# A change to a kernel

A Trainium2 kernel in raw Bass. Each change is traced through the code before it is run; then its result is given, and at the end why.

## The inputs

From the reference program:

~~~python
D_MODEL = 1024
BATCH = 1
SEQ = 256
DEPTH = 1
DEC_BATCH = 1
DEC_SEQ = 2048
PAST_LEN = 128
ATT_HEADS = 8
KV_HEADS = 2
HEAD_DIM = 64
GQA_GROUP = ATT_HEADS // KV_HEADS
ATT_W = ATT_HEADS * HEAD_DIM
WINDOW = 128
BLOCK = 128
N_BUCKETS = 32
MAX_DIST = 128
HY_CH = D_MODEL - ATT_W
SHORT_K = 3
FILTER_HIDDEN = 64
N_BANDS = 16
POS_DIM = 1 + 2 * N_BANDS
FAST_DECAY_PCT = 0.3
SLOW_DECAY_PCT = 1.5
DECAY_TARGET = 1e-2
IN_W = 3 * HY_CH + (ATT_HEADS + 2 * KV_HEADS) * HEAD_DIM
D_FF = -(-8 * D_MODEL // (3 * 256)) * 256
EPS = 1e-6
kernel_name = "hymba_style_hyena_window_gqa_encoder"
_drawn_inputs = setup_inputs
def setup_inputs(seed: int = 0) -> dict:
    key = jax.random.key(seed)
    ks = jax.random.split(key, 24)
    nrm = lambda k, shape, s: jax.random.normal(k, shape, jnp.float32) * s
    return {
        "x_prompt": nrm(ks[0], (BATCH, SEQ, D_MODEL), 1.0),
        "x_sample": nrm(ks[1], (DEC_BATCH, DEC_SEQ, D_MODEL), 1.0),
        "norm1": 1.0 + nrm(ks[2], (DEPTH, D_MODEL), 0.02),
        "w_in": nrm(ks[3], (DEPTH, D_MODEL, IN_W), D_MODEL ** -0.5),
        "conv_w": nrm(ks[4], (DEPTH, SHORT_K, 3 * HY_CH), SHORT_K ** -0.5),
        "conv_b": nrm(ks[5], (DEPTH, 3 * HY_CH), 0.02),
        "f_w1": nrm(ks[6], (DEPTH, POS_DIM, FILTER_HIDDEN), POS_DIM ** -0.5),
        "f_b1": nrm(ks[7], (DEPTH, FILTER_HIDDEN), 0.02),
        "f_freq": 1.0 + nrm(ks[8], (DEPTH, FILTER_HIDDEN), 0.02),
        "f_w2": nrm(ks[9], (DEPTH, FILTER_HIDDEN, FILTER_HIDDEN), FILTER_HIDDEN ** -0.5),
        "f_b2": nrm(ks[10], (DEPTH, FILTER_HIDDEN), 0.02),
        "f_w3": nrm(ks[11], (DEPTH, FILTER_HIDDEN, 2 * HY_CH), FILTER_HIDDEN ** -0.5),
        "hy_skip": nrm(ks[12], (DEPTH, HY_CH), 1.0),
        "q_gain": 1.0 + nrm(ks[13], (DEPTH, HEAD_DIM), 0.02),
        "k_gain": 1.0 + nrm(ks[14], (DEPTH, HEAD_DIM), 0.02),
        "sink": nrm(ks[15], (DEPTH, ATT_HEADS), 0.5),
        "rel_bias": nrm(ks[16], (N_BUCKETS, ATT_HEADS), 0.5),
        "hy_gain": 1.0 + nrm(ks[17], (DEPTH, HY_CH), 0.02),
        "at_gain": 1.0 + nrm(ks[18], (DEPTH, ATT_W), 0.02),
        "w_out": nrm(ks[19], (DEPTH, D_MODEL, D_MODEL), D_MODEL ** -0.5),
        "norm2": 1.0 + nrm(ks[20], (DEPTH, D_MODEL), 0.02),
        "w_gate_up": nrm(ks[21], (DEPTH, D_MODEL, 2 * D_FF), D_MODEL ** -0.5),
        "w_down": nrm(ks[22], (DEPTH, D_FF, D_MODEL), D_FF ** -0.5),
    }
def setup_inputs(seed=0):
    import zlib
    import numpy as np
    out = dict(_drawn_inputs(seed))
    spreads = {}
    factors = {'conv_b': 3.008,
     'f_b1': 3.137,
     'f_freq': 5.406,
     'f_b2': 2.736,
     'q_gain': 5.386,
     'k_gain': 5.625,
     'sink': 8.0,
     'hy_gain': 5.013,
     'at_gain': 5.449,
     'norm2': 5.226}
    for name, (base, spread) in spreads.items():
        noise = np.random.default_rng([zlib.crc32(name.encode()), seed]).standard_normal(out[name].shape)
        drawn = base * np.exp(spread * noise) if base else spread * noise
        out[name] = __import__('jax').numpy.asarray(drawn.astype(out[name].dtype))
    for name, factor in factors.items():
        out[name] = (out[name] * factor).astype(out[name].dtype)
    return out
~~~

## The kernel

This version passes the check below. Parts that the changes do not touch are left out, as marked.

~~~python
import math
from contextlib import ExitStack
import concourse.bass as bass
from concourse import mybir
P = 128
D = 1024
KT = D // P
LS, LP = 2048, 256
T = LS + LP
NTT = T // P
CH = 384
NCH = T // CH
HY = 512
CT = HY // P
HEADS, KVH, HD = 8, 2, 64
FF = 2816
FT = FF // P
N1, N2 = 128, 16
NOCT = P // 8
# ... lines 20 to 38 left out
    def sb(self, name, shape, dt=F32):
        return self.ctx.enter_context(self.nc.sbuf_tensor(f"{self.tag}_{name}", shape, dt))
    def ps(self, name, shape):
        return self.ctx.enter_context(self.nc.psum_tensor(f"{self.tag}_{name}", shape, F32))
    def sem(self, name):
        if self.spare:
            return self.spare.pop()
        self.own.append(self.ctx.enter_context(self.nc.semaphore(f"{self.tag}_{name}")))
        return self.own[-1]
# ... lines 48 to 61 left out
def triple(pe, out, still, moving, start, stop, goes_on=False):
    pe.matmul(out, still[0], moving[0], start=start, stop=False, skip_group_check=goes_on)
    pe.matmul(out, still[0], moving[1], start=False, stop=False, skip_group_check=goes_on)
    return pe.matmul(out, still[1], moving[0], start=False, stop=stop, skip_group_check=goes_on)
# ... lines 66 to 81 left out
class Place:
    def __init__(self, nc, tag, base):
        self.nc, self.tag, self.end = nc, tag, base
    def sb(self, name, shape, dt=F32):
        size = 4 * math.prod(shape[1:]) if dt != BF16 else 2 * math.prod(shape[1:])
        held = self.nc.alloc_sbuf_tensor_at(f"{self.tag}_{name}", shape, dt, offset=self.end)
        self.end += (size + 31) // 32 * 32
        return held
def front(nc, ctx, early, x, w_in, norm1, conv, gains, block_ones, ident_in, z, f_w1, f_w2, f_w3, f_cols, skip, decay, fwd, inv, p_fwd, p_inv, dft16,
# ... lines 91 to 94 left out
    HT = T // 2
# ... lines 96 to 158 left out
    def course(now, norm_rows, weights, turn, u_turn, first_half, second_half, evict):
# ... lines 160 to 170 left out
        for r in range(ROUNDS):
            end = units_of(r) - 1
# ... lines 173 to 182 left out
            for i in range(units_of(r)):
# ... lines 184 to 212 left out
                if i == end and r == ROUNDS - 1:
                    yield
                if i < end or r == ROUNDS - 1:
# ... lines 216 to 220 left out
    pr = Place(nc, "pr", SB0)
# ... lines 222 to 228 left out
    gbc_at = pr.end
# ... lines 230 to 236 left out
    cx_at = pr.end
    cx = pr.sb("cx", [P, 2, 2, CH + 2])
    ust_at = pr.end
    ust = pr.sb("ust", [P, 2, 3, P])
    g16 = pr.sb("g16", [P, 3, 2, P], F32R)
    fi = Place(nc, "fi", pr.end)
# ... lines 243 to 262 left out
    fs = Place(nc, "fs", pr.end)
    sa = fs.sb("a", [P, 2, 4, HY])
    sahi = fs.sb("ahi", [P, 2, 4, HY], F32R)
    salo = fs.sb("alo", [P, 2, 4, HY], F32R)
    sout = fs.sb("out", [P, 2, 2, HY])
    ur = Place(nc, "ur", fs.end)
# ... lines 269 to 271 left out
    uhi = ur.sb("uhi", [P, 2, HY], F32R)
    ulo = ur.sb("ulo", [P, 2, HY], F32R)
    ptable = ur.sb("ptable", [P, 2, 2, 2 * LP], F32R)
    qe = Place(nc, "pr", ur.end)
    oc = qe.sb("oc", [P, 2, CH])
# ... lines 277 to 294 stand in the diff
    ir = Place(nc, "ir", pr.end)
    iz = ir.sb("z", [P, 2, 2, HY])
    zhi = ir.sb("zhi", [P, 2, 2, HY], F32R)
    zlo = ir.sb("zlo", [P, 2, 2, HY], F32R)
    itab = ir.sb("table", [P, 2, 2, 2, P], F32R)
    rows_at = ir.end
    rows = ir.sb("rows", [P, 2, HY])
    bias = ir.sb("bias", [P, HEADS, CH])
    bias_end = ir.end
    kept_on = Place(nc, "am", qp.end)
    early_q = kept_on.sb("q", [P, HEADS, P])
    early_k = kept_on.sb("kk", [P, 2, 2, 2, T // 3], F32R)
    br = Place(nc, "br", qe.end - 4 * 2 * 2 * CH - 16928)
# ... lines 308 to 312 left out
    kvst = [Place(nc, "pr", at).sb(name, [P, 2, CH], F32R) for name, at in (("kvst_a", ust_at), ("kvst_b", gbc_at))]
    t_in, t_summed, t_out = r.sems("t_in", 2), r.sem("t_summed"), r.sems("t_out", 2)
    TP, TB = 28, 3
    blocks = Place(nc, "tw", 221408).sb("blocks", [P, TB, 4, P])
# ... lines 317 to 322 left out
    gen = held.ps("gen", [P, 4, 512])
# ... lines 324 to 345 left out
    g_in, a_in, a_high, a_low = f.dma_sem("g_in"), f.sems("a_in", 4), f.sem("a_high"), f.sem("a_low")
    eighths, out_a, out_v, k_stored = f.sem("eighths"), f.sem("out_a"), f.sem("out_v"), f.dma_sems("k_stored", 2)
    y = Room(nc, ctx, "hy")
    us_in, ut_in, ptable_in, pinv_in = y.sems("us_in", 2), y.dma_sems("ut_in", 2), y.dma_sem("ptable_in"), y.dma_sem("pinv_in")
    u_high, u_low, u_spectral, uo_re, uo_im = (y.sem(n) for n in ("u_high", "u_low", "u_spectral", "uo_re", "uo_im"))
    uo_stored, zo_stored, rows_stored = y.dma_sems("uo_stored", 2), y.dma_sems("zo_stored", 2), y.dma_sems("rows_stored", 2)
# ... lines 352 to 357 stand in the diff
    kv_stored = y.dma_sems("kv_stored", 2)
    masked, hot_in, row_sum, row_copied, row_out, fallen_in, flipped, bias_out = (
        y.sem(n) for n in ("masked", "hot_in", "row_sum", "row_copied", "row_out", "fallen_in", "flipped", "bias_out"))
    handed_on, q_first, k_first = y.sem("handed_on"), y.sem("q_first"), y.dma_sem("k_first")
    free_again = f.own + [*us_in, u_high, u_low, u_spectral, uo_re, uo_im, *ha_in, *hk_in, ha_high, ha_low, h_spectral, y_summed, y_high,
# ... lines 363 to 368 left out
        return xs[:, (GT * rd + j) % 5, 512 * h:512 * h + 512].rearrange("p (k c) -> p k c", k=4)
    mlp = gen[0:64, 0:3, 0:CH]
    NJ = NOCT + 2
    def whole(w):
# ... lines 373 to 378 stand in the diff
             first_u, u_step, product_step, return_step, first_z, z_step, eighth_parts, z_parts, opening):
        while now[0] < 2:
            yield
        wave(0, 0)
# ... lines 383 to 418 left out
        for t in range(NOCT):
# ... lines 420 to 432 left out
        for j in range(NJ + 2):
            if j < NJ:
# ... lines 435 to 452 left out
    def sync(sp, opening):
# ... lines 454 to 466 left out
        def bring_w(n):
# ... lines 468 to 474 left out
            for col, size, to in pieces if len(pieces) > 1 else ():
                sp.dma_start(raw[:, n % 2, :, to:to + size], w_in[:, :, col:col + size]).then_inc(raw_in[n % 2], 16)
        def constants():
            for dst, src in ((cw[:], conv), (gq[:], gains), (ones[:], block_ones)):
                sp.dma_start(dst, src).then_inc(consts, 16)
            for dst, src in ((zt[:], z), (w1[:], f_w1), (w2[:], f_w2), (cols[:], f_cols), (w3in[0:64, 0], f_w3[:, 0:HY]),
                             (w3in[0:64, 1], f_w3[:, HY:2 * HY]), (w3in[64:128, 1], f_w3[:, HY:2 * HY])):
                sp.dma_start(dst, src).then_inc(f_consts, 16)
# ... lines 483 to 504 left out
        def store(rd, i, c):
            g = rd - NG
            to = CH * (2 * g + c)
            if is_hyena(rd, i):
                k = x0_tile(i)
                sp.wait_ge(hyena_out, hyena_number(rd, i, c) + 1)
                for a0, a1, o in kept(rd, c):
                    sp.dma_start(x0_dram[k, :, to + a0:to + a1], cx[:, k % 2, c, a0 + o:a1 + o]).then_inc(x0_out[k % 2][c], 16)
            elif i < 6:
                m = query_number(rd, i, c)
                sp.wait_ge(normed, m + 1)
                sp.dma_start(qk_dram[i - 2, :, to:to + CH], oc[:, m % 2, :]).then_inc(q_out[m % 2], 16)
            elif i == 6:
                sp.wait_ge(k_low, 2 * g + c + 1)
                sp.dma_start(k2_dram[:, :, to:to + CH].rearrange("b p c -> p b c"), kvst[c][:].bitcast(F32)).then_inc(kv_stored[c], 16)
# ... lines 520 to 523 left out
        def bring_blocks(m):
# ... lines 525 to 529 left out
            for i in range(2):
                src = w_down[:, 2 * n + i, :].rearrange("p (h c) -> p h c", h=2)[:, :, o:o + P]
                sp.dma_start(blocks[:, m % TB, 2 * i:2 * i + 2], src).then_inc(t_in[m % 2], 16)
# ... lines 533 to 574 left out
        def eighth(t, c):
            if 2 * t + c + 4 < 2 * NOCT:
                bring_a(2 * t + c + 4)
        def bring_u(t):
            if t >= 2:
                sp.wait_ge(u_low, t - 1)
            src = u_samples[t] if t < N2 else u_rows[t * P:(t + 1) * P, :]
            sp.dma_start(us[:, t % 2, :], src).then_inc(us_in[t % 2], 16)
        def first_u():
            for s in range(2):
                sp.wait_ge(u_stored[s], 16 * NU // 2)
            bring_u(0)
# ... lines 587 to 602 stand in the diff
                for s in range(2):
                    sp.wait_ge(k_stored[s], 8 * NOCT)
                bring_k(0)
                bring_k(1)
        def product_step(j):
# ... lines 608 to 610 left out
            elif 2 <= j < NOCT:
                bring_octet(j)
        def return_step(j):
            if -1 <= j < NJ - 3:
                bring_k(j + 3)
        def bring_z(t):
            if t >= 2:
# ... lines 618 to 625 stand in the diff
            if t + 2 < N2:
                bring_z(t + 2)
            if t == 0:
                sp.wait_ge(masked, 1)
                sp.dma_start(brow[0:32, :], rel_bias).then_inc(hot_in, 16)
# ... lines 631 to 659 left out
    def gpsimd(pool, opening):
# ... lines 661 to 672 left out
        def evict(rd, i, c):
            if rd < NG:
                sum_blocks(event(rd, i, c) - 2)
            if rd < NG and i % 2:
                n = CH + 2 if split_chunk(rd, c) else CH
                pool.wait_ge(hyena_out, hyena_number(rd, i, c) + 1)
                pool.tensor_tensor(cx[:, 1, c, 0:n], cx[:, 0, c, 0:n], cx[:, 1, c, 0:n], ALU.mult).then_inc(gated, 1)
        def wave(half, layer):
            if half == 0:
                if layer == 0:
                    pool.wait_ge(f_consts, 16 * 7)
                    pool.wait_ge(x_low, 8)
                    pool.tensor_tensor(w3[0:64, 0, :], w3in[0:64, 0, :], w3in[0:64, 1, :], ALU.add).then_inc(w3_sum, 1)
                    pool.tensor_tensor(w3[0:64, 1, :], w3in[0:64, 0, :], w3in[0:64, 1, :], ALU.subtract).then_inc(w3_sum, 1)
                    pool.tensor_scalar(w3[64:128, 0, :], w3in[64:128, 1, :], -1.0, None, ALU.mult).then_inc(w3_sum, 1)
# ... lines 688 to 691 left out
        def bring_table(t):
            if t < N2:
                pool.dma_start(table[:, t % 2].rearrange("p a b -> p (a b)"), fwd[t]).then_inc(table_in[t % 2], 16)
            else:
                k, n = (t - N2) // 2, t % 2
                for c in range(2):
                    o = c * LP + k * P
                    pool.dma_start(table[:, n, :, c * P:(c + 1) * P], p_fwd[:, n, :, o:o + P]).then_inc(table_in[n], 16)
        def store_part(w):
            pool.wait_ge(copied_a, w + 1)
            pool.wait_ge(copied_v, w + 1)
            if w < 2 * N2:
                dst = f_dram[w // 2, :, w % 2 * 2 * HY:(w % 2 + 1) * 2 * HY]
            else:
                dst = kp_dram[w - 2 * N2]
            pool.dma_start(dst, out[:, w % 2].rearrange("p a c -> p (a c)")).then_inc(stored[w % 2], 16)
# ... lines 708 to 721 left out
        def store_k(t):
            pool.wait_ge(out_a, t + 1)
            pool.wait_ge(out_v, t + 1)
            pool.dma_start(k_dram[t], sout[:, t % 2].rearrange("p a c -> p (a c)")).then_inc(k_stored[t % 2], 16)
        def eighth(t, c):
# ... lines 727 to 730 left out
            if t == 2:
                bring_ut(0)
                bring_ut(1)
                pool.dma_start(ptable[:], p_fwd).then_inc(ptable_in, 16)
        def bring_ut(t):
            pool.dma_start(ut[:, t % 2].rearrange("p a b -> p (a b)"), fwd[t]).then_inc(ut_in[t % 2], 16)
        def first_u():
            store_k(NOCT - 1)
        def store_u(t):
            pool.wait_ge(uo_re, t + 1)
            pool.wait_ge(uo_im, t + 1)
            pool.dma_start(a_dram[t], uo[:, t % 2].rearrange("p q c -> p (q c)")).then_inc(uo_stored[t % 2], 16)
        def u_step(t):
            if t + 2 < N2:
# ... lines 745 to 759 stand in the diff
        def store_z(o):
# ... lines 761 to 768 stand in the diff
            store_z(NJ - 2)
            bring_itab(0)
            bring_itab(1)
        def store_y(t):
# ... lines 773 to 791 left out
        pool.dma_start(g16[:], dft16).then_inc(g_in, 16)
# ... lines 793 to 796 left out
    def tensor(pe, opening):
# ... lines 798 to 807 left out
        def idle_turns(n):
            zeros = out[:, 0, 0, :].bitcast(BF16)
            for _ in range(n):
                pe.matmul(gen[:, 3, 0:CH], zeros[:, 0:P], zeros[:, P:P + CH], start=True, stop=True)
# ... lines 812 to 892 left out
        def wave(half, layer):
# ... lines 894 to 900 left out
            for c in range(3):
                a = slice(HT * half + CH * c, HT * half + CH * c + CH)
                last = pe.matmul(mlp[:, c, :], w2[:] if layer else w1[:], arg[:, a] if layer else zt[:, a], start=True, stop=True)
            last.then_inc(hidden, 1)
        def transform(w):
# ... lines 906 to 909 left out
            for c in range(2):
                if w:
                    pe.wait_ge((copied_a, copied_v)[c], w)
                o = slice(c * P, (c + 1) * P)
                triple(pe, gen[:, 2 + c, :], (table[:, t % 2, 0, o], table[:, t % 2, 1, o]),
                       (hhi[:, t % 2, w % 2], hlo[:, t % 2, w % 2]), True, True).then_inc(spectral, 1)
        def made_step(t):
            if 2 <= t < N2 + 2:
                transform(2 * (t - 2))
            if t < NTT:
# ... lines 920 to 925 left out
                for d in range(2):
                    last = triple(pe, gen[:, d, :], (fhi[:, t % 2], flo[:, t % 2]), (w3hi[:, d], w3lo[:, d]), True, True)
# ... lines 928 to 931 left out
        def prompt(k):
            pe.wait_ge(h_low, NTT)
            for c in range(2):
                pe.wait_ge((copied_a, copied_v)[c], 2 * N2 + k)
                for n in range(2):
                    pe.wait_ge(table_in[n], 16 * (N2 // 2) + 32 * (k + 1))
                    o = slice(c * P, (c + 1) * P)
                    last = triple(pe, gen[:, 2 + c, :], (table[:, n, 0, o], table[:, n, 1, o]), (hhi[:, n, c], hlo[:, n, c]), n == 0, n == 1)
                last.then_inc(spectral, 1)
        def eighth(t, c):
            if t == 0:
                pe.wait_ge(g_in, 16)
# ... lines 944 to 948 left out
            for n, (m, q) in enumerate((((0, 0), (2, 1)), ((1, 2), (0, 3)))[c]):
                last = triple(pe, gen[:, 2 * (t % 2) + c, :], (g16[:, m, 0], g16[:, m, 1]), (sahi[:, t % 2, q], salo[:, t % 2, q]), n == 0, n == 1)
            last.then_inc(eighths, 1)
        def u_step(t):
            if t < 2:
                pe.wait_ge(out_a, NOCT - 1 + t)
                pe.wait_ge(out_v, NOCT - 1 + t)
            pe.wait_ge(ut_in[t % 2], 16 * (t // 2) + 16)
            pe.wait_ge(u_low, t + 1)
            for c in range(2):
                if t >= 2:
                    pe.wait_ge((uo_re, uo_im)[c], t - 1)
                o = slice(c * P, (c + 1) * P)
                triple(pe, gen[:, 2 * (t % 2) + c, :], (ut[:, t % 2, 0, o], ut[:, t % 2, 1, o]), (uhi[:, t % 2], ulo[:, t % 2]), True, True).then_inc(u_spectral, 1)
        def product_step(j):
            if j == 0:
                pe.wait_ge(ptable_in, 16)
                pe.wait_ge(u_low, NTT)
                pe.wait_ge(uo_re, N2)
# ... lines 968 to 984 stand in the diff
                return
            pe.wait_ge(y_low, j + 1)
            if j == 0:
                pe.wait_ge(pinv_in, 16)
# ... lines 989 to 1006 stand in the diff
            if t >= 2:
                pe.wait_ge(rows_copied, t - 1)
            for c in range(2):
                last = triple(pe, gen[:, t % 2, :], (itab[:, t % 2, 0, c], itab[:, t % 2, 1, c]), (zhi[:, t % 2, c, :], zlo[:, t % 2, c, :]), c == 0, c == 1)
            last.then_inc(inverse_done, 1)
            if t == 2:
                pe.wait_ge(hot_in, 32)
                pe.matmul(gen[0:HEADS, 2, :], brow[:], hot[:], start=True, stop=True).then_inc(row_sum, 1)
            if 6 <= t < 6 + HEADS:
                turn_bias(t - 6)
        def turn_bias(n):
# ... lines 1018 to 1022 left out
            pe.matmul(gen[:, 2 + n % 2, 0:CH], fl[:], fallen[:, n, :], start=True, stop=True).then_inc(flipped, 1)
# ... lines 1024 to 1030 left out
    def scalar(act, opening):
        def norm(n):
# ... lines 1033 to 1039 left out
            act.activation(stat[:, n % 2, 1:2], stat[:, n % 2, 0:1], ACT.Sqrt, scale=1.0 / D, bias=eps[:]).then_inc(rooted, 1)
        def weights(n):
# ... lines 1042 to 1044 left out
            act.copy(whi[:, n % 2], raw[:, n % 2]).then_inc(w_high, 1)
        def turn(rd, j):
            q = turn_number(rd, j)
            if rd and j < 2:
                act.wait_ge(unit_done, 2 * first_unit(rd) - 1)
                if j == 0 and rd != NG:
                    act.copy(xhi[:, :, 0:1], xhi[:, :, GT * P:GT * P + 1].bitcast(F32)).then_inc(edge_high, 1)
# ... lines 1052 to 1056 left out
            elif j < GT:
                for h in range(2):
                    act.wait_ge(x_turned, 2 * q + h + 1)
                    act.copy(xs[:, n % 5, 512 * h:512 * h + 512], turned[:, h, :]).then_inc(x_copied, 1)
            for h in range(2):
# ... lines 1062 to 1067 left out
                if j == GT:
                    act.copy(xhi[:, 4 * h:4 * h + 4, GT * P + 1:GT * P + 2], got[:, :, 0:1]).then_inc(x_high, 1)
                else:
                    act.copy(xhi[:, 4 * h:4 * h + 4, place(rd, j):place(rd, j) + P], got).then_inc(x_high, 1)
        def u_turn(e):
            was = v_event(e - 3)
            if was is not None:
# ... lines 1075 to 1077 left out
                act.copy(v_part(kvst[c], 0), turned[:, c, 0:CH].rearrange("p (j g c) -> p j g c", j=3, g=2)).then_inc(v_high, 1)
# ... lines 1079 to 1084 left out
            act.copy(ust[:, m % 2], turned[:, m % 2, 0:CH].rearrange("p (j c) -> p j c", j=3)).then_inc(u_copied, 1)
        def root(m):
# ... lines 1087 to 1089 left out
            act.activation(rt[:, m % 2, :], turned[:, m % 2, 0:CH], ACT.Sqrt, scale=1.0 / HD, bias=eps[:]).then_inc(roots, 1)
        def evict(rd, i, c):
            act.wait_ge(unit_done, event(rd, i, c) + 1)
            if is_hyena(rd, i):
                n = CH + 2 if split_chunk(rd, c) else CH
                if rd < NG:
                    typ, k, m = i % 2, i // 2, 8 * rd + i // 2 * 2 + c
                    w, to = cw[:, typ, k, :], cx[:, typ, c, 0:n]
                    if m >= 2:
                        act.wait_ge((gated, u_turned)[typ], m - 1)
                else:
                    k = x0_tile(i)
                    w, to = cw[:, 2, k, :], cx[:, k % 2, c, 0:n]
# ... lines 1103 to 1108 left out
                act.activation(to, acc[:, c, 1:1 + n], ACT.Identity, bias=w[:, 3:4], scale=w[:, 1:2]).then_inc(centred, 1)
                return
            m, j = query_number(rd, i, c), other_number(rd, i, c)
            if j == 0:
                for s in range(2):
                    act.wait_ge(k_stored[s], 8 * NOCT)
                act.wait_ge(eighths, 2 * NOCT)
            if i == 7:
                sums_out(act)
                dst = vc[:, c, :]
                if rd > NG:
                    act.wait_ge(v_turned, 2 * (rd - NG) - 1 + c)
            else:
                dst = qc[:, m % 3, :]
# ... lines 1123 to 1127 left out
            if i < 7:
# ... lines 1129 to 1131 left out
                act.activation(sq[:, m % 2, :], dst, ACT.Square).then_inc(squared, 1)
            if 10 * (rd - NG) < m <= 10 * (rd - NG + 1):
                root(m - 1)
            if i == 7:
# ... lines 1136 to 1144 left out
                act.copy(kvst[c][:, 0, :], oc[:, c, :]).then_inc(k_high, 1)
        def wave(half, layer):
            if half == 0 and layer == 0:
                act.wait_ge(w3_sum, 4)
                act.copy(w3hi[:], w3[:]).then_inc(w3_high, 1)
        def wave_end(half, layer):
# ... lines 1151 to 1161 left out
            act.copy(feat[64:128, t, 0:1], feat[0:64, t, 0:1]).then_inc(feat_first, 1)
# ... lines 1163 to 1165 left out
        def feature_high(t):
            if t >= 2:
                act.wait_ge(made, t - 1)
            act.copy(fhi[:, t % 2, :], feat[:, t, :]).then_inc(f_high, 1)
        def part_out(w):
# ... lines 1171 to 1173 left out
            act.copy(out[:, w % 2, 0, :], gen[:, 2, :]).then_inc(copied_a, 1)
            if whole(w):
                act.wait_ge(spectral, 2 * w + 2)
                act.copy(out[:, w % 2, 1, :], gen[:, 3, :]).then_inc(copied_v, 1)
        def made_step(t):
            if t:
# ... lines 1180 to 1182 left out
                act.copy(hhi[:, (t - 1) % 2], h[:]).then_inc(h_high, 1)
# ... lines 1184 to 1192 left out
        def eighth_high(n):
            act.wait_ge(a_in[n % 4], 16 * (n // 4) + 16)
            if n >= 4:
                act.wait_ge(eighths, n - 3)
            o = slice(n % 2 * 2, n % 2 * 2 + 2)
            act.copy(sahi[:, n // 2 % 2, o], sa[:, n // 2 % 2, o]).then_inc(a_high, 1)
# ... lines 1199 to 1201 left out
        def eighth(t, c):
            if t + 1 < NOCT:
# ... lines 1204 to 1206 left out
            act.wait_ge(eighths, 2 * t + 1)
            if t >= 2:
                act.wait_ge(k_stored[t % 2], 16 * (t // 2))
            act.copy(sout[:, t % 2, 0, :], gen[:, 2 * (t % 2), :]).then_inc(out_a, 1)
        def u_part(t):
# ... lines 1212 to 1214 left out
            act.copy(uhi[:, t % 2], us[:, t % 2]).then_inc(u_high, 1)
        def first_u():
            u_part(0)
        def u_step(t):
            u_part(t + 1)
            act.wait_ge(u_spectral, 2 * t + 1)
            if t >= 2:
                act.wait_ge(uo_stored[t % 2], 16 * (t // 2))
            act.copy(uo[:, t % 2, 0, :], gen[:, 2 * (t % 2), :]).then_inc(uo_re, 1)
# ... lines 1224 to 1230 stand in the diff
        def y_part(j):
            act.wait_ge(y_summed, 2 * j + 2)
            if j == 0:
                for s in range(2):
# ... lines 1235 to 1244 stand in the diff
            if j == NJ - 2:
                y_part(NJ - 1)
            if j >= 1:
                o = j - 1
# ... lines 1249 to 1255 stand in the diff
            if t >= 2:
                act.wait_ge(inverse_done, t - 1)
            act.copy(zhi[:, t % 2], iz[:, t % 2]).then_inc(z_high, 1)
        def z_parts():
            z_part(0)
        def z_step(t):
# ... lines 1262 to 1266 left out
            act.copy(rows[:, t % 2, :], gen[:, t % 2, :]).then_inc(rows_copied, 1)
# ... lines 1268 to 1274 left out
    def vector(dve, opening):
        def norm(n):
# ... lines 1277 to 1281 left out
            dve.scalar_tensor_tensor(xs[:, n % 5, :], xs[:, n % 5, :], stat[:, n % 2, 2:3], gbc[:], ALU.mult, ALU.mult).then_inc(scaled, 1)
# ... lines 1283 to 1285 left out
        def turn(rd, j):
# ... lines 1287 to 1298 left out
            for h in range(2):
                got = turned_rows(rd, j, h)
                if j == GT:
                    o, got = slice(GT * P + 1, GT * P + 2), got[:, :, 0:1]
                else:
                    o = slice(place(rd, j), place(rd, j) + P)
                dve.wait_ge(x_high, 2 * q + h + 1)
                dve.tensor_tensor(xlo[:, 4 * h:4 * h + 4, o], got, xhi[:, 4 * h:4 * h + 4, o].bitcast(F32), ALU.subtract).then_inc(x_low, 1)
        def finish(m):
# ... lines 1308 to 1316 left out
            dve.scalar_tensor_tensor(oc[:, m % 2, :], qc[:, m % 3, :], gain, rt[:, m % 2, :], ALU.mult, ALU.mult).then_inc(normed, 1)
        def evict(rd, i, c):
            if is_hyena(rd, i):
# ... lines 1320 to 1322 left out
                w, to = cw[:, typ, k, :], cx[:, at, c, 0:n]
                dve.wait_ge(centred, j + 1)
                dve.scalar_tensor_tensor(to, acc[:, c, 0:n], w[:, 0:1], to, ALU.mult, ALU.add).then_inc(tapped, 1)
                dve.wait_ge(tapped, j + 1)
                dve.scalar_tensor_tensor(to, acc[:, c, 2:2 + n], w[:, 2:3], to, ALU.mult, ALU.add).then_inc(hyena_out, 1)
# ... lines 1328 to 1338 left out
        def wave(half, layer):
            if half == 0 and layer == 0:
                dve.wait_ge(consts, 16 * 3)
                dve.tensor_scalar(gq[:, 0:1], gq[:, 0:1], HD ** -0.5, None, ALU.mult).then_inc(gain_ready, 1)
# ... lines 1343 to 1347 left out
            dve.tensor_scalar(thirds(a), mlp, cols[:, 2 * layer:2 * layer + 1], cols[:, 1:2], ALU.add, ALU.mult).then_inc(phased, 1)
            dve.wait_ge(phased, n + 1)
            dve.tensor_scalar(w, a, 0.15915494309189535, ROUNDER, ALU.mult, ALU.add).then_inc(wrapped[half], 1)
            dve.wait_ge(wrapped[half], 4 * layer + 1)
            dve.tensor_scalar(w, w, -ROUNDER, None, ALU.add).then_inc(wrapped[half], 1)
        def wave_mid(half, layer):
# ... lines 1354 to 1358 left out
            dve.scalar_tensor_tensor(a, w, -TWO_PI_HI, a, ALU.mult, ALU.add).then_inc(wrapped[half], 1)
            dve.wait_ge(wrapped[half], 4 * layer + 3)
            dve.scalar_tensor_tensor(a, w, -TWO_PI_LO, a, ALU.mult, ALU.add).then_inc(wrapped[half], 1)
# ... lines 1362 to 1367 left out
        def part_out(w):
# ... lines 1369 to 1373 left out
            dve.tensor_copy(out[:, w % 2, 1, :], gen[:, 3, :]).then_inc(copied_v, 1)
# ... lines 1375 to 1379 left out
        def weigh_step(t):
# ... lines 1381 to 1383 left out
            if t < NTT:
# ... lines 1385 to 1388 left out
                dve.tensor_tensor(h[:, 0, :], gen[:, 0, :], dec[:, t % 2, :], ALU.mult).then_inc(weighed, 1)
                if t % N2 == 0:
                    dve.wait_ge(skip_in, 16)
                    dve.wait_ge(weighed, t + 1)
                    dve.tensor_tensor(h[0:1, 0, :], h[0:1, 0, :], skip_row[:], ALU.add)
                dve.tensor_tensor(h[:, 1, :], gen[:, 1, :], dec[:, t % 2, :], ALU.mult).then_inc(weighted, 1)
# ... lines 1395 to 1398 left out
        def eighth_low(n):
            s, o = n // 2 % 2, slice(n % 2 * 2, n % 2 * 2 + 2)
# ... lines 1401 to 1405 left out
        def eighth(t, c):
            if t + 1 < NOCT:
# ... lines 1408 to 1410 left out
            dve.wait_ge(eighths, 2 * t + 2)
            if t >= 2:
                dve.wait_ge(k_stored[t % 2], 16 * (t // 2))
            dve.tensor_copy(sout[:, t % 2, 1, :], gen[:, 2 * (t % 2) + 1, :]).then_inc(out_v, 1)
        def u_part(t):
            dve.wait_ge(u_high, t + 1)
            dve.tensor_tensor(ulo[:, t % 2], us[:, t % 2], uhi[:, t % 2].bitcast(F32), ALU.subtract).then_inc(u_low, 1)
        def first_u():
            u_part(0)
        def u_step(t):
            u_part(t + 1)
            dve.wait_ge(u_spectral, 2 * t + 2)
            if t >= 2:
                dve.wait_ge(uo_stored[t % 2], 16 * (t // 2))
            dve.tensor_copy(uo[:, t % 2, 1, :], gen[:, 2 * (t % 2) + 1, :]).then_inc(uo_im, 1)
            if t == N2 - 1:
                u_part(t + 2)
        def octet_low(t):
            dve.wait_ge(ha_high, t + 1)
# ... lines 1430 to 1448 stand in the diff
        def z_part(t):
            dve.wait_ge(z_high, t + 1)
            dve.tensor_tensor(zlo[:, t % 2], iz[:, t % 2], zhi[:, t % 2].bitcast(F32), ALU.subtract).then_inc(z_low, 1)
        def z_parts():
# ... lines 1453 to 1455 left out
        def z_step(t):
            if t + 1 < N2:
                z_part(t + 1)
            if t == 2:
                dve.wait_ge(row_sum, 1)
                dve.tensor_copy(rel[:], gen[0:HEADS, 2, :]).then_inc(row_copied, 1)
            if 6 <= t < 6 + HEADS:
                dve.wait_ge(flipped, t - 5)
                dve.tensor_copy(bias[:, t - 6, :], gen[:, 2 + t % 2, 0:CH]).then_inc(bias_out, 1)
# ... lines 1465 to 1519 left out
def mixers(nc, ctx, middle, spare, carried, steps, sink, w_hy, w_at, hy_gain, at_gain, qk_dram, k2_dram, v2_dram, y_rows, x0_dram, x, h_dram, norm2, xt_dram, used_up):
# ... lines 1521 to 1526 left out
        return P if n in (0, NS) else 0
# ... lines 1528 to 1560 left out
    z1.end = 82304
# ... lines 1562 to 1569 left out
    yhi, ylo = z3.sb("yhi", [P, 2, KT, P], F32R), z3.sb("ylo", [P, 2, KT, P], F32R)
# ... lines 1571 to 1617 left out
    def sync(sp):
        def bring_q(n):
# ... lines 1620 to 1624 left out
            to = q_next if n == 1 else q
            for d in range(2):
                sp.dma_start(to[64 * d:64 * d + 64], q_heads[:, :, n * P:(n + 1) * P]).then_inc(q_in, 16)
# ... lines 1628 to 1702 left out
    def gpsimd(pool):
# ... lines 1704 to 1713 left out
        def lay_out(n):
# ... lines 1715 to 1718 left out
            pool.tensor_copy(rdb[:], rd.to_broadcast([P, 4, 2, HD])).then_inc(laid_out, 1)
            pool.wait_ge(laid_out, n + 1)
        def scale(n):
            pool.wait_ge(rd_copied, n + 1)
            pool.wait_ge(outed, 2 * n + 2)
            pool.tensor_tensor(ao[:, n % 2], ao[:, n % 2], rdt[:], ALU.mult).then_inc(scaled, 1)
            pool.wait_ge(scaled, n + 1)
        def hyena_low(t):
# ... lines 1727 to 1729 left out
            pool.tensor_tensor(ylo[:, t % 2, 0:CT], yp[:], yhi[:, t % 2, 0:CT].bitcast(F32), ALU.subtract).then_inc(yh_low, 1)
# ... lines 1731 to 1799 left out
    def tensor(pe):
# ... lines 1801 to 1807 left out
        def score_head(n, h):
# ... lines 1809 to 1820 left out
            still, at = qs[:, n % 2, 2 * (h % 4) + h // 4, :], k0
            while at < k0 + nk:
                c, end = at // 6, min(k0 + nk, at // 6 * 6 + 6)
# ... lines 1824 to 2056 left out
    def vector(dve):
# ... lines 2058 to 2105 left out
        def add(t, a):
# ... lines 2107 to 2204 left out
def swiglu(nc, ctx, spare, done, xt_dram, xsum_dram, dsum_dram, h_dram, w_gate_up, w_down, y):
    NG, GT = 3, NTT // 3
    NC = FT // 2
    NQ = NG * NC
    WT = GT * P
    HT = WT // 2
# ... lines 2211 to 2220 left out
    EARLY, FIRST_LATE = 7, 1
    C11, C22, C12, C21 = range(4)
    TURN = {C11: 0, C22: 1, C21: 2, C12: 3}
    HELD = {C11: A11, C21: A12, C22: A22, C12: S3}
# ... lines 2225 to 2230 left out
    SUM_DOWN = {2: 3, 3: 0, 4: 1, 5: 2}
    BEFORE_ON = {0: 5 - NK, 1: 6 - NK, 2: 0, 3: 1, 4: 2, 5: 4, 6: 3}
    DR, AR = 3, 2
# ... lines 2234 to 2254 left out
    ahi = [at(f"ahi{i}", [P, HT], (130720, 68224)[i], F32R) for i in range(AR)]
    alo = [at(f"alo{i}", [P, HT], (132256, 227520)[i], F32R) for i in range(AR)]
# ... lines 2257 to 2309 left out
    def sync(sp):
# ... lines 2311 to 2368 left out
        def store_late(q, odd):
# ... lines 2370 to 2374 left out
            for i in range(2):
                dst = dsum_dram[2 * i:2 * i + 2, :, EARLY + n // 4, o:o + P]
                sp.dma_start(dst.rearrange("x p c -> p x c"), late[i][:]).then_inc(late_out, 16)
        def bring_d(q, k):
# ... lines 2379 to 2392 left out
            if k in RAW_DOWN:
                row, half = RAW_DOWN[k]
                src = w_down[:, f + row, 512 * half:512 * half + 512]
            else:
                src = dsum_dram[SUM_DOWN[k], :, q % NC, :]
# ... lines 2398 to 2604 left out
    def tensor(pe):
        def product(s, at):
# ... lines 2607 to 2787 left out
    def vector(dve):
        def corner(s, c):
# ... lines 2790 to 2798 left out
            to = acts[:, HELD[c]] if p else silu[c][:]
# ... lines 2800 to 2824 left out
        def add(q, k):
# ... lines 2826 to 2834 left out
            to = halves[half][:, :, o]
# ... lines 2836 to 2950 left out
def build(nc, given, y):
# ... lines 2952 to 2955 left out
    f_dram, k_dram = scratch(nc, "f_dram", (N2, P, 4 * HY)), scratch(nc, "k_dram", (NOCT, P, 2 * HY))
    kp_dram, row_dram = scratch(nc, "kp_dram", (2, P, 2 * HY)), scratch(nc, "row_dram", (HEADS, 512))
    a_dram, z_dram = scratch(nc, "a_dram", (N2, P, 2 * HY)), scratch(nc, "z_dram", (NOCT, P, 2 * HY))
# ... lines 2959 to 3001 left out
def _tables():
# ... lines 3003 to 3033 left out
    dft16 = parts(g)
# ... lines 3035 to 3079 left out
~~~

## The check

Each version is built for the chip and then run in the instruction-level simulator with its race detector on. The run must end, and the outputs must be finite and agree with the reference within bounds. A version can fail by a data race, a semaphore race, a deadlock, NaN or inf, wrong values, a read of memory that it has not written, or a refusal by the build. The simulator fills memory that was never written with NaN and refuses most reads of bytes that still belong to an earlier tile.

## Change 1, to the kernel above

~~~diff
--- before.py
+++ after.py
@@ -277,18 +277,21 @@
     vc = qe.sb("vc", [P, 2, CH])
     hs = Place(nc, "sp", pr.end)
     ha = hs.sb("a", [P, 2, 2, HY])
-    hk = hs.sb("k", [P, 2, 2, HY])
+    alo = Place(nc, "sp", hs.end - 4 * 2 * 2 * HY).sb("alo", [P, 2, 2, HY], F32R)
+    hk = hs.sb("k", [P, 2, 2, 2, HY])
     ahi = hs.sb("ahi", [P, 2, 2, HY], F32R)
-    alo = hs.sb("alo", [P, 2, 2, HY], F32R)
+    g4_at = hs.end
     pa = hs.sb("pa", [P, 2, HY])
     pb = hs.sb("pb", [P, 2, HY])
-    yf = hs.sb("yf", [P, 2, HY])
+    crossed = hs.sb("crossed", [P, 2, HY])
+    g4 = Place(nc, "sp", g4_at).sb("g4", [P, 3, 2, P], F32R)
     qp = Place(nc, "pr", hs.end)
     qc = qp.sb("qc", [P, 3, CH])
     sq = qp.sb("sq", [P, 2, CH])
     rt = qp.sb("rt", [P, 2, CH])
     he = Place(nc, "sp", fs.end)
     yhi = he.sb("yhi", [P, 2, 2, HY], F32R)
+    yf = Place(nc, "sp", he.end).sb("yf", [P, 2, 2, HY])
     ylo = he.sb("ylo", [P, 2, 2, HY], F32R)
     zo = he.sb("zo", [P, 2, 2, HY])
     pinv = he.sb("pinv", [P, 2, 2, 2, LP], F32R)
@@ -352,6 +355,7 @@
     ha_in, hk_in, ha_high, ha_low = y.sems("ha_in", 2), y.sems("hk_in", 2), y.sem("ha_high"), y.sem("ha_low")
     h_spectral, product, y_summed, y_high, y_low = (y.sem(n) for n in ("h_spectral", "product", "y_summed", "y_high", "y_low"))
     returned, z_copied = y.sem("returned"), y.sem("z_copied")
+    g_stacked, swapped = y.sem("g_stacked"), y.sem("swapped")
     z_in, z_high, z_low, itab_in = y.sems("z_in", 2), y.sem("z_high"), y.sem("z_low"), y.dma_sems("itab_in", 2)
     inverse_done, rows_copied = y.sem("inverse_done"), y.sem("rows_copied")
     k_high, k_low, v_high, v_low = (y.sem(n) for n in ("k_high", "k_low", "v_high", "v_low"))
@@ -373,6 +377,12 @@
         return w % 2 == 1 and w < 2 * N2
     def thirds(tile64):
         return tile64.rearrange("p (a c) -> p a c", a=3)
+    def quads(rows8, c):
+        return rows8.rearrange("(n h k) x -> h n k x", h=2, k=4)[c]
+    def products(j):
+        return 2 * min(j, 2) + 3 * max(j - 2, 0)
+    def z_stores(o):
+        return 16 + 64 * (o // 2) if o % 2 == 0 else 64 * (o // 2 + 1)
     def half_of(tile64, half):
         return tile64[:, HT * half:HT * half + HT]
     def side(now, wave, wave_mid, wave_end, made_step, weigh_step, prompt, first_eighth, eighth,
@@ -587,16 +597,22 @@
             bring_u(1)
         def bring_k(j):
             if j >= 2:
-                sp.wait_ge(product, 2 * j - 2)
-            src = kp_dram[j] if j < 2 else k_dram[j - 2]
-            sp.dma_start(hk[:, j % 2].rearrange("p q c -> p (q c)"), src).then_inc(hk_in[j % 2], 16)
+                sp.wait_ge(product, products(j - 1))
+            if j < 2:
+                sp.dma_start(hk[:, j, 0].rearrange("p q c -> p (q c)"), kp_dram[j]).then_inc(hk_in[j], 16)
+                return
+            for c in range(2):
+                for d in range(2):
+                    sp.dma_start(hk[64 * d:64 * d + 64, j % 2, c].rearrange("p q c -> p (q c)"), quads(k_dram[j - 2], c)).then_inc(hk_in[j % 2], 16)
         def bring_octet(t):
             if t == 0:
                 for s in range(2):
                     sp.wait_ge(uo_stored[s], 8 * N2)
             if t >= 2:
-                sp.wait_ge(ha_low, t - 1)
-            sp.dma_start(ha[:, t % 2].rearrange("p q c -> p (q c)"), a_dram[:, 8 * t:8 * t + 8, :]).then_inc(ha_in[t % 2], 16)
+                sp.wait_ge(h_spectral, 2 * t + 2)
+            for c in range(2):
+                for d in range(2):
+                    sp.dma_start(ha[64 * d:64 * d + 64, t % 2, c], a_dram[:, 8 * t + 4 * c:8 * t + 4 * c + 4, HY * d:HY * d + HY]).then_inc(ha_in[t % 2], 16)
         def u_step(t):
             bring_u(t + 2)
             if t == N2 - 2:
@@ -618,8 +634,8 @@
                 sp.wait_ge(z_low, t - 1)
             sp.dma_start(iz[:, t % 2].rearrange("p q c -> p (q c)"), z_dram[:, 8 * t:8 * t + 8, :]).then_inc(z_in[t % 2], 16)
         def first_z():
-            sp.wait_ge(zo_stored[0], 16 * 9)
-            sp.wait_ge(zo_stored[1], 16 * 8)
+            for o in (NJ - 2, NJ - 3):
+                sp.wait_ge(zo_stored[o % 2], z_stores(o))
             bring_z(0)
             bring_z(1)
         def z_step(t):
@@ -745,15 +761,34 @@
                 pool.wait_ge(u_spectral, 2 * t + 2)
                 bring_ut(t + 2)
             store_u(t)
+            if t == 0:
+                pool.wait_ge(eighths, 2 * NOCT)
+                rows4 = dft16.rearrange("(n h k) m s c -> h n k (m s c)", h=2, k=4)[0]
+                for d in range(2):
+                    pool.dma_start(g4[64 * d:64 * d + 64].rearrange("p m s c -> p (m s c)"), rows4).then_inc(g_in, 16)
+            if t == 4:
+                pool.wait_ge(g_in, 16 * 3)
+                for way in range(2):
+                    for a, b in ((0, 0), (0, 1), (1, 0), (1, 1)):
+                        m = 0 if a == b else (1, 2)[(a + way) % 2]
+                        rows64 = slice(64 * a, 64 * a + 64)
+                        to = g16[rows64, way, :, 64 * b:64 * b + 64].rearrange("p s (k c) -> p s k c", c=4)
+                        pool.tensor_copy(to, g4[rows64, m].bitcast(F32).rearrange("p s (k c) -> p s k c", c=8)[:, :, :, 0:4]).then_inc(g_stacked, 1)
         def product_step(j):
+            if j == 0:
+                for d in range(2):
+                    pool.wait_ge(uo_stored[d], 8 * N2)
             if j == 1:
                 pool.wait_ge(h_spectral, 4)
                 pool.dma_start(pinv[:], p_inv).then_inc(pinv_in, 16)
-            pool.wait_ge(product, 2 * j + 2)
-            if j:
-                pool.wait_ge(y_low, j)
-            pool.tensor_tensor(yf[:, 0, :], pa[:, 0, :], pb[:, 1, :], ALU.subtract).then_inc(y_summed, 1)
-            pool.tensor_tensor(yf[:, 1, :], pa[:, 1, :], pb[:, 0, :], ALU.add).then_inc(y_summed, 1)
+            pool.wait_ge(product, products(j + 1))
+            if j >= 2:
+                pool.wait_ge(returned, 2 * j - 2)
+                for c in range(2):
+                    pool.tensor_tensor(yf[:, j % 2, c, :], pa[:, c, :], pb[:, c, :], ALU.add).then_inc(y_summed, 1)
+                return
+            pool.tensor_tensor(yf[:, j, 0, :], pa[:, 0, :], pb[:, 1, :], ALU.subtract).then_inc(y_summed, 1)
+            pool.tensor_tensor(yf[:, j, 1, :], pa[:, 1, :], pb[:, 0, :], ALU.add).then_inc(y_summed, 1)
         def return_step(j):
             if j >= 2:
                 store_z(j - 2)
@@ -761,8 +796,10 @@
             pool.wait_ge(z_copied, 2 * o + 2)
             if o == 0:
                 pool.dma_start(y_rows[LS:T].rearrange("(q p) c -> p q c", p=P), zo[:, 0]).then_inc(zo_stored[0], 16)
-            else:
-                pool.dma_start(z_dram[o - 1], zo[:, o % 2].rearrange("p q c -> p (q c)")).then_inc(zo_stored[o % 2], 16)
+                return
+            for c in range(2):
+                for d in range(2):
+                    pool.dma_start(quads(z_dram[o - 1], c)[:, :, HY * d:HY * d + HY], zo[64 * d:64 * d + 64, o % 2, c]).then_inc(zo_stored[o % 2], 16)
         def bring_itab(t):
             pool.dma_start(itab[:, t % 2].rearrange("p a b c -> p (a b c)"), inv[t]).then_inc(itab_in[t % 2], 16)
         def first_z():
@@ -968,17 +1005,18 @@
                 pe.wait_ge(uo_im, N2)
             if j >= 2:
                 pe.wait_ge(ha_low, j - 1)
+                pe.wait_ge(product, products(j))
+                if j == 2:
+                    pe.wait_ge(g_stacked, 8)
+                for c in range(2):
+                    triple(pe, gen[:, c, :], (g16[:, 0, 0], g16[:, 0, 1]), (ahi[:, j % 2, c], alo[:, j % 2, c]), True, True).then_inc(h_spectral, 1)
+                return
             for c in range(2):
                 if j:
                     pe.wait_ge(product, 2 * j - 1 + c)
                 for n in range(2):
-                    if j < 2:
-                        o = slice(c * LP + j * P, c * LP + (j + 1) * P)
-                        still, moving = (ptable[:, n, 0, o], ptable[:, n, 1, o]), (uhi[:, n], ulo[:, n])
-                    else:
-                        m, q = (((0, 0), (2, 1)), ((1, 0), (0, 1)))[c][n]
-                        still, moving = (g16[:, m, 0], g16[:, m, 1]), (ahi[:, j % 2, q], alo[:, j % 2, q])
-                    last = triple(pe, gen[:, c, :], still, moving, n == 0, n == 1)
+                    o = slice(c * LP + j * P, c * LP + (j + 1) * P)
+                    last = triple(pe, gen[:, c, :], (ptable[:, n, 0, o], ptable[:, n, 1, o]), (uhi[:, n], ulo[:, n]), n == 0, n == 1)
                 last.then_inc(h_spectral, 1)
         def return_step(j):
             if j < 0:
@@ -989,18 +1027,17 @@
             for c in range(2):
                 if j >= 2:
                     pe.wait_ge(z_copied, 2 * (j - 2) + c + 1)
-                for n in range(2):
-                    if j < 2:
+                if j < 2:
+                    for n in range(2):
                         o = slice(c * P, (c + 1) * P)
                         last = triple(pe, gen[:, 2 + c, :], (pinv[:, j, n, 0, o], pinv[:, j, n, 1, o]), (yhi[:, j % 2, n], ylo[:, j % 2, n]),
                                       j + n == 0, j + n == 2)
-                    else:
-                        m, q = (((0, 0), (1, 1)), ((2, 0), (0, 1)))[c][n]
-                        last = triple(pe, gen[:, 2 + c, :], (g16[:, m, 0], g16[:, m, 1]), (yhi[:, j % 2, q], ylo[:, j % 2, q]), n == 0, n == 1)
+                else:
+                    last = triple(pe, gen[:, 2 + c, :], (g16[:, 1, 0], g16[:, 1, 1]), (yhi[:, j % 2, c], ylo[:, j % 2, c]), True, True)
                 last.then_inc(returned, 1)
         def z_step(t):
             if t < 2:
-                pe.wait_ge(product, 2 * NJ)
+                pe.wait_ge(product, products(NJ))
                 pe.wait_ge(z_copied, 2 * (NJ - 1))
             pe.wait_ge(itab_in[t % 2], 16 * (t // 2) + 16)
             pe.wait_ge(z_low, t + 1)
@@ -1224,7 +1261,7 @@
             if t == N2 - 1:
                 u_part(t + 2)
         def octet_high(t):
-            act.wait_ge(ha_in[t % 2], 16 * (t // 2) + 16)
+            act.wait_ge(ha_in[t % 2], 64 * (t // 2) + 64)
             if t >= 2:
                 act.wait_ge(h_spectral, 2 * t + 2)
             act.copy(ahi[:, t % 2], ha[:, t % 2]).then_inc(ha_high, 1)
@@ -1235,10 +1272,16 @@
                     act.wait_ge(uo_stored[s], 8 * N2)
             if j >= 2:
                 act.wait_ge(returned, 2 * j - 2)
-            act.copy(yhi[:, j % 2], yf[:]).then_inc(y_high, 1)
+            act.copy(yhi[:, j % 2], yf[:, j % 2]).then_inc(y_high, 1)
         def product_step(j):
             if j:
                 y_part(j - 1)
+            if j >= 2:
+                for c in range(2):
+                    act.wait_ge(h_spectral, 2 * j + 1 + c)
+                    act.wait_ge(product, products(j) + c)
+                    act.activation(crossed[0:64, c], gen[64:128, c, :], ACT.Copy, scale=-1.0).then_inc(swapped, 1)
+                    act.copy(crossed[64:128, c], gen[0:64, c, :]).then_inc(swapped, 1)
             if 1 <= j < NJ - 1:
                 octet_high(j - 1)
         def return_step(j):
@@ -1249,7 +1292,7 @@
                 for c in range(2):
                     act.wait_ge(returned, 2 * j + c + 1)
                     if o >= 2:
-                        act.wait_ge(zo_stored[o % 2], 16 * (o // 2))
+                        act.wait_ge(zo_stored[o % 2], z_stores(o - 2))
                     act.copy(zo[:, o % 2, c, :], gen[:, 2 + c, :]).then_inc(z_copied, 1)
         def z_part(t):
             act.wait_ge(z_in[t % 2], 16 * (t // 2) + 16)
@@ -1430,19 +1473,33 @@
             dve.tensor_tensor(alo[:, t % 2], ha[:, t % 2], ahi[:, t % 2].bitcast(F32), ALU.subtract).then_inc(ha_low, 1)
         def y_part(j):
             dve.wait_ge(y_high, j + 1)
-            dve.tensor_tensor(ylo[:, j % 2], yf[:], yhi[:, j % 2].bitcast(F32), ALU.subtract).then_inc(y_low, 1)
+            dve.tensor_tensor(ylo[:, j % 2], yf[:, j % 2], yhi[:, j % 2].bitcast(F32), ALU.subtract).then_inc(y_low, 1)
         def product_step(j):
-            if j:
-                y_part(j - 1)
-            if 1 <= j < NJ - 1:
+            if j < 2:
+                if j:
+                    y_part(j - 1)
+                    octet_low(j - 1)
+                    dve.wait_ge(y_summed, 2 * j)
+                if j == 0:
+                    dve.wait_ge(g_stacked, 8)
+                dve.wait_ge(hk_in[j % 2], 16)
+                for c, dst in enumerate((pa, pb)):
+                    dve.wait_ge(h_spectral, 2 * j + c + 1)
+                    by = gen[:, c:c + 1, :].to_broadcast([P, 2, HY])
+                    dve.tensor_tensor(dst[:], hk[:, j, 0], by, ALU.mult).then_inc(product, 1)
+                return
+            dve.wait_ge(hk_in[j % 2], 64 * (j // 2) + 16)
+            dve.wait_ge(y_summed, 2 * j)
+            dve.wait_ge(h_spectral, 2 * j + 2)
+            for c in (1, 0):
+                if c == 0:
+                    dve.wait_ge(swapped, 4 * j - 6)
+                dve.tensor_tensor(pa[:, c], hk[:, j % 2, c, 0], gen[:, c, :], ALU.mult).then_inc(product, 1)
+            y_part(j - 1)
+            dve.wait_ge(swapped, 4 * j - 4)
+            dve.tensor_tensor(pb[:], hk[:, j % 2, :, 1], crossed[:], ALU.mult).then_inc(product, 1)
+            if j < NJ - 1:
                 octet_low(j - 1)
-            dve.wait_ge(hk_in[j % 2], 16 * (j // 2) + 16)
-            if j:
-                dve.wait_ge(y_summed, 2 * j)
-            for c, dst in enumerate((pa, pb)):
-                dve.wait_ge(h_spectral, 2 * j + c + 1)
-                by = gen[:, c:c + 1, :].to_broadcast([P, 2, HY])
-                dve.tensor_tensor(dst[:], hk[:, j % 2], by, ALU.mult).then_inc(product, 1)
         def return_step(j):
             if j == NJ - 2:
                 y_part(NJ - 1)
~~~

### Trace

1. The diff, hunk by hunk.
- Placement: `alo` now overlays `ha`. `hk` doubles to [P,2,2,2,HY]. `crossed` is new, `g4` overlays `pa`/`pb`, and `yf` [P,2,2,HY] overlays `ylo`.
- New semaphores `g_stacked`, `swapped`; helpers `quads`, `products`, `z_stores`.
- SP: `bring_k` and `bring_octet` issue four DMAs for octets; `bring_octet` waits on `h_spectral`; `first_z` uses `z_stores`.
- Pool: loads `g4`, rewrites `g16[:, 0:2]` in 8 copies, writes `yf[:, j % 2]`, stores `zo` in four DMAs.
- PE: one triple per bank for j >= 2; waits on `products(j)` and `g_stacked`.
- ACT: fills `crossed` from `gen` banks 0 and 1; new `ha_in` and `zo_stored` counts.
- DVE: three products per step for j >= 2; `y_part` and `octet_low` are moved.

2. Placement, in bytes from `pr.end`. Old `hs`: 4 × 8192 + 3 × 4096 = 45056. New: `ha` 8192, `hk` 16384, `ahi` 8192, then `pa`, `pb`, `crossed` at 4096 each, total 45056. `qp` and `kept_on` do not move. `g4` is 3072 bytes at 32768, inside `pa`. `fs` spans `sa` 0–16384, `sahi` to 32768, `salo` to 49152, so `g4` lies on `salo`. The line `pool.wait_ge(eighths, 2 * NOCT)` puts the `g4` load and the `g16` rewrite after the PE's last reads of both. Closed.

3. `g4` against `pa`. `g_in` is 16 from `g16`, plus 32 from two loads: 48 = `16 * 3`. DVE writes `pa` at j = 0 after `g_stacked >= 8`, and PE waits on the same count at j = 2. The copies read `g4` as F32 and write `g16` as float32r in SBUF, on the same partitions on both sides, with shape [64,2,16,4] on both. No breach shows.

4. `product` counts. `products` gives 0, 2, 4, 7, 10 for j = 0..4, and 4 + 48 = 52 for NJ = 18. DVE increments 2, 2, then 3 per step, which matches. In `bring_k(j)`, `products(j-1)` covers steps up to j−2, the last reader of slot j % 2. For j = 4 that is 7, which includes `pb` of step 2.

5. `hk_in` counts. Slot 0 reaches 16 (j=0), 80 (j=2), 144 (j=4); slot 1 reaches 16, then 80 (j=3). The DVE wait `64 * (j // 2) + 16` gives 80, 80, 144. `bring_k(4)` waits for a product that follows the wait for 80, so no later load can help fill that count.

6. Are PSUM banks 0 and 1 kept to one engine at a time? Step j = 2, with `products(2)` = 4:
- DVE waits `h_spectral >= 6`, then reads bank 1 and brings `product` to 5.
- ACT c=0 waits `h_spectral >= 5` and `product >= 4`, reads bank 0 twice, and brings `swapped` to 2.
- DVE c=0 waits `swapped >= 4j − 6` = 2, then reads bank 0, bringing `product` to 6.
- ACT c=1 waits `product >= 5`, so it reads bank 1 after DVE has finished there; `swapped` reaches 4.
- `pb` waits `swapped >= 4` and brings `product` to 7.
- PE at j = 3 waits `product >= 7`, which is after all readers of both banks.

At j = 17 the waits are `swapped` 62 and 64, against 4 × 16 = 64 increments. The Trainium skill, "PSUM — Partial Sum Buffer", says two reading engines in one bank × quadrant also collide; these waits keep ACT and DVE apart. ACT's next write of `crossed` waits for `products(j)`, which follows the `pb` read.

7. The `pb` product has two SBUF inputs, both starting at partition 0. ACT's shifted copies span 64 partitions from 0 or 64, with scale as an immediate. The printed lines show no illegal operand; any builder limit on the partition shift is not shown.

8. `yf` over `ylo`. Pool writes `yf[:, j % 2]` after `returned >= 2j − 2`, which is PE's last read of `ylo` for step j−2 (returns of step j−2 end at 2(j−1)). That also follows `y_low` of j−2, so the dropped wait is covered. ACT reads after `y_summed`, and DVE subtracts in place after `y_high`. The first write is at j = 0, onto `ur` bytes from offset 8192 past `fs.end`. The declarations of `ur` before `uhi` are left out. From their uses, `us` (4096), `ut` (about 4096) and `uo` (8192) fill 16384 bytes, which would put `uo` under `yf`, with the new `uo_stored >= 8 * N2` wait guarding it; the order is not shown. `pa`/`pb` reuse is closed by `y_summed >= 2j`.

9. `ha` under `alo`. `bring_octet(t)` waits `h_spectral >= 2t + 2`. Octet t−2 is consumed at PE step j = t, whose increments end at 2t + 2. The count is right. `ha_in` gains 64 per load, and `64 * (t // 2) + 64` matches.

10. Does the later wait close a cycle? SP step j calls `bring_octet(j)`, needing PE step j. PE step j needs `ha_low >= j − 1` (octet j−2) and `products(j)`. For j = 2, octet 0 comes from DVE step 1. For j = 3, octet 1 comes at the end of DVE step 2, after ACT's `octet_high(1)`, itself after `crossed`. Octet 2 is loaded after PE step 2 and split in step 3. `bring_k(j + 3)` stands in SP `return_step(j)` and waits `products(j + 2)`, so DVE step j+1 must finish. In the old code it waited `2j + 4`, also step j+1. The loop order (lines 435–452) is left out. If `return_step(j−2)` runs in iteration j, `bring_k(j+1)` waits for step j−1, which needs octet j−3 and `hk` j−1, both issued earlier. No cycle forms.

11. Pool step j waits `returned >= 2j − 2`, that is PE return j−2. That needs `y_low >= j − 1` (DVE step j−1), and `z_copied` from ACT's return j−3. ACT's `y_part(j−1)` needs Pool step j−1. DVE step j does `pa`, then `y_part(j−1)`, which needs ACT's `y_part(j−1)`, issued before `crossed`. Each of these links points to an earlier step, except the one to ACT's `y_part(j−1)`, which stands first in ACT's step j. PE's step j+1 needs Pool step j−1 only through DVE step j, so return j−2 is reachable.

12. `zo_stored`. Slot 0: o=0 gives 16, o=2 gives 80. Slot 1: o=1 gives 64, o=3 gives 128. These equal `z_stores`. ACT's return j makes o = j−1, up to 16. `first_z` waits `z_stores(16)` = 16 + 8 × 64 = 528 and `z_stores(15)` = 8 × 64 = 512. Both are reached.

13. Values. `a_dram[:, rows, :]` orders partitions as (n, k8), and the new halves as (n, k4), with real on 0–63 and imaginary on 64–127. `rows4` takes rows (n, h=0, k). Columns `(k c)` with c=8 are cut to 0:4, giving the 64×64 block matrix.
- Way 0: block (0,1) = m1 and block (1,0) = m2. So Re = m0·re + m2·im and Im = m1·re + m0·im, which equals the old `((0,0),(2,1)),((1,0),(0,1))`.
- Way 1: block (0,1) = m2 and block (1,0) = m1. So Re = m0·re + m1·im and Im = m2·re + m0·im, which equals the old return table.
- Product: the top half is kr·re + ki·(−im) and the bottom half kr·im + ki·re.
- `quads` applies the same split to `k_dram` and `z_dram`.

This assumes `dft16` is the same for each of the 8 rows; `_tables` is left out.

14. Weighing. Every new count matches its increments, the banks alternate under explicit waits, and the algebra reproduces the old tables. The riskiest new access is the pair of ACT and DVE reads of banks 0 and 1, closed by `swapped >= 4 * j - 6` and `product >= products(j) + c`. The next is the first `yf` write over `ur`, which rests on the `uo_stored` wait. The remaining doubt lies in the unseen loop order and in the overlay and float32r checks. The version is expected to pass.

Verdict before the run: it passes the check (chance of passing: 66 in 100).

### Result

The version passed the check. It also gave the right result on a Trainium2 chip.

## Why change 1 passed

A near version failed with a data race:

~~~text
RaceCondition: Single-core race (core 0)
WRITE(sp_pa_101) without proper synchronization with prior op READ(sp_g4_104) which is Pool instruction #241, but this WRITE is only synchronized with Pool instructions through #220.
Prior Instruction I-3396 :  PL TensorCopy out=[dt.float32r@pr_g16_65_set+256:[[768, 64], [128, 2], [1, 64]]] in=[dt.float32@sp_g4_104_set:[[768, 64], [8, 32], [1, 4]]]  update:S[hy_g_stacked]++1
Current Instruction I-29437 : DVE TensorTensor wait:S[hy_h_spectral]>=1 out=[dt.float32@sp_pa_101_set:[[1024, 128], [1, 1024]]] in=[dt.float32@sp_k_99_set:[[4096, 128], [1, 1024]], dt.float32@pr_gen_set:[[2048, 128], [0, 2], [1, 512]]] op=AluOpType.mult  update:S[hy_product]++1
~~~

From that version to this one (the hunks that bear on the fault; 7 others are left out):

~~~diff
--- before.py
+++ after.py
@@ -1478,4 +1481,6 @@
                     octet_low(j - 1)
                     dve.wait_ge(y_summed, 2 * j)
+                if j == 0:
+                    dve.wait_ge(g_stacked, 8)
                 dve.wait_ge(hk_in[j % 2], 16)
                 for c, dst in enumerate((pa, pb)):
~~~

The easiest place to break is the overlay `g4 = Place(nc, "sp", g4_at)`. `g4_at` is taken just before `pa`, so `g4` (3 × 2 × 128 × 4 = 3072 bytes) lies inside `pa` (4096 bytes). Pool reads `g4` in eight `tensor_copy` instructions at `t == 4`, each incrementing `g_stacked`. DVE then writes all of `pa` at j = 0.

The rule comes from the Trainium skill, "Trainium Architecture — The Big Picture": engines run in parallel and synchronize only through semaphores. The write therefore needs a wait that covers the last read. `if j == 0: dve.wait_ge(g_stacked, 8)` supplies it, with 2 × 4 = 8 copies.

The near version lacks that line, and its message names the pair. I-3396 is a Pool copy reading `sp_g4_104` and updating `hy_g_stacked`. I-29437 is the DVE product writing `sp_pa_101`, waiting on `hy_h_spectral >= 1`. The write is synchronized with Pool only through #220, and the read is #241. PE's `pe.wait_ge(g_stacked, 8)` stands at j == 2, too late to order a write at j = 0. No chip run of the near version is shown.

Banks 0 and 1 alternate between ACT and DVE under `swapped >= 4 * j - 6` and `product >= products(j) + c`.

The trace in hindsight. Step 3 decided it: it placed `g4` under `pa` and closed the reuse with `g_stacked >= 8`. Step 14 left that access out of its ranking, though the near version failed there.

Step 1 is false in "`g4` overlays `pa`/`pb`": 3072 bytes from offset 32768 end at 35840, inside `pa` (32768 to 36864), as step 2 has it. The other counts hold: 45056, 48, 52, 62/64, 528/512.

Steps 8 (order of `ur`), 10 (loop order) and 13 (`dft16` rows) rested on left-out lines or a guess. The pass settles the overlay, float32r and partition-shift doubts and shows no cycle; the chip run gave right values.

To carry over. When a short-lived staging tensor is placed on the bytes of another buffer in raw Bass, find the first write to that buffer on each engine and check that it is ordered after all of the staging reads, as here by a wait for their full count. A wait on that count by another engine at a later step does not order the earlier write.
